# A change to a kernel

A Trainium2 kernel in raw Bass. Each change is traced through the code before it is run; then its result is given, and at the end why.

## The inputs

From the reference program:

~~~python
D_MODEL = 2048
BATCH = 1
SEQ = 256
DEPTH = 1
F32 = jnp.float32
MIX_WIDTH = D_MODEL
N_MIXERS = 4
GROUP_WIDTH = MIX_WIDTH // N_MIXERS
SWA_HEADS = 8
SWA_KV_HEADS = 2
SWA_HEAD_DIM = GROUP_WIDTH // SWA_HEADS
WINDOW = 128
SWA_BLOCK = 128
CONV_CH = GROUP_WIDTH
CONV_WIDTH = 31
MLA_HEADS = 4
MLA_Q_LORA = 512
MLA_KV_LORA = 256
MLA_NOPE = 128
MLA_ROPE = 64
MLA_V = GROUP_WIDTH // MLA_HEADS
MLA_QBLK = 128
ROPE_THETA = 10000.0
SSM_CH = GROUP_WIDTH
SSM_GROUP_IN = 16
SSM_GROUPS = SSM_CH // SSM_GROUP_IN
SSM_STATE = 64
DT_MIN = 0.001
DT_MAX = 0.1
REL_BUCKETS = 32
REL_MAX_DIST = 128
MEM_TOKENS = 256
XA_HEADS = 4
XA_HEAD_DIM = 128
N_EXPERT_GROUPS = 4
EXPERTS_PER_GROUP = 8
N_EXPERTS = N_EXPERT_GROUPS * EXPERTS_PER_GROUP
EXPERT_TOPK = 2
EXPERT_FF = 512
EXPERT_BLOCK = 256
NORM_EPS = 1e-6
NEG_INF = -1e30
IN_WIDTH = sum(IN_SPLITS)
kernel_name = 'hybrid_parallel_heads_hmoe_trunk'
~~~

The reference program's inputs, by name, type and shape:

~~~text
x: float32 [1, 256, 2048]
mem: float32 [1, 256, 2048]
rel_bias: float32 [32, 8]
ln_mix_g: float32 [1, 2048]
w_in: float32 [1, 2048, 3136]
swa_qn_g: float32 [1, 64]
swa_kn_g: float32 [1, 64]
swa_sinks: float32 [1, 8]
conv_dw_w: float32 [1, 31, 512]
conv_dw_b: float32 [1, 512]
conv_ln_g: float32 [1, 512]
conv_ln_b: float32 [1, 512]
conv_pw_w: float32 [1, 512, 512]
conv_pw_b: float32 [1, 512]
mla_qa_g: float32 [1, 512]
mla_kva_g: float32 [1, 256]
mla_wq_b: float32 [1, 512, 768]
mla_wkv_b: float32 [1, 256, 1024]
mla_qn_nope_g: float32 [1, 128]
mla_qn_rope_g: float32 [1, 64]
mla_kn_nope_g: float32 [1, 128]
mla_kn_rope_g: float32 [1, 64]
ssm_a_re: float32 [1, 32, 64]
ssm_a_im: float32 [1, 32, 64]
ssm_log_dt: float32 [1, 32]
ssm_b_re: float32 [1, 32, 64, 16]
ssm_b_im: float32 [1, 32, 64, 16]
ssm_c_re: float32 [1, 32, 16, 64]
ssm_c_im: float32 [1, 32, 16, 64]
ssm_d: float32 [1, 512]
ssm_glu_w: float32 [1, 512, 512]
ssm_glu_b: float32 [1, 512]
mix_out_g: float32 [1, 2048]
w_out: float32 [1, 2048, 2048]
ln_cross_g: float32 [1, 2048]
mem_ln_g: float32 [1, 2048]
xa_wq: float32 [1, 2048, 512]
xa_wk: float32 [1, 2048, 512]
xa_wv: float32 [1, 2048, 512]
xa_qn_g: float32 [1, 128]
xa_kn_g: float32 [1, 128]
xa_wo: float32 [1, 512, 2048]
ln_moe_g: float32 [1, 2048]
moe_w_group: float32 [1, 2048, 4]
moe_b_group: float32 [1, 4]
moe_w_expert: float32 [1, 2048, 32]
moe_b_expert: float32 [1, 32]
moe_w_gate: float32 [1, 32, 2048, 512]
moe_w_up: float32 [1, 32, 2048, 512]
moe_w_down: float32 [1, 32, 512, 2048]
~~~

## The kernel

This version passes the check below. Parts that the changes do not touch are left out, as marked.

~~~python
from contextlib import ExitStack
import numpy as np
import concourse.bass as bass
from concourse import mybir
F32 = mybir.dt.float32
F32R = mybir.dt.float32r
I32 = mybir.dt.int32
U32 = mybir.dt.uint32
ALU = mybir.AluOpType
ACT = mybir.ActivationFunctionType
AX = mybir.AxisListType
P = 128
T = 256
TT = T // P
D = 2048
KD = D // P
GW = 512
GC = GW // P
# ... lines 19 to 21 left out
CONV_W = 31
# ... lines 23 to 82 left out
def task_order():
    t = [f"xT{tt}{q}" for tt in range(TT) for q in range(4)]
    t += ["u0", "u1", "ssmP", "params", "bias", "za0", "ssmB0", "ssmB1", "ssmC0", "ssmC1"]
    t += [f"bu{j}" for j in range(HALF)]
    t += ["za1", "zg0", "zg1", "cq0", "y0"]
# ... lines 88 to 110 left out
IN_COLS = {"u": (2624, 512), "za": (768, 512), "zg": (1280, 512), "cq": (1792, 512), "ckv": (2304, 320),
           "sq": (0, 512), "skv": (512, 256)}
WO_ORDER = (2, 3, 1, 0)
def piece_order():
    w = [(g, q) for g in ("u", "za", "zg", "cq", "ckv", "sq", "skv") for q in range(4)]
# ... lines 116 to 124 left out
LAST_USE = {"u": "u1", "za": "za1", "zg": "zg1", "cq": "cq1", "ckv": "ckv1", "sq": "sq1", "skv": "skv1",
# ... lines 126 to 133 left out
ROW = {}
ROW_SIZE = (("conv_dw_b", 4), ("conv_ln_g", 4), ("conv_ln_b", 4), ("conv_pw_b", 4), ("ssm_glu_b", 4), ("ssm_d", 4),
            ("mix_out_g", 16), ("mla_qn_nope_g", 1), ("mla_kn_nope_g", 1), ("xa_qn_g", 1), ("xa_kn_g", 1),
            ("swa_qn_g", 1), ("swa_kn_g", 1))
NROW = 0
for _n, _w in ROW_SIZE:
    ROW[_n] = NROW
    NROW += _w
TAPS = CONV_W * GC
SEMS = [
    "psum_filled", "psum_drained", "act_order", "dve_order", "pool_order",
    "const_in", "bias_in", "x_in0", "x_in1", "params_in", "ssm_in", "gain_in", "rows_in", "mem_in", "mem1_in",
    "mem_gain_in", "cross_gain_in", "moe_gain_in", "router_in", "dist_out", "band_in",
    "zeroed", "mean_sq", "xn", "step_size", "lam_in", "lam_out", "ssm_lam", "ssm_b", "ssm_c", "scan_done",
    "conv_done", "cq_n", "ckv_n", "mq_n", "mkv_n", "sq_n", "mem_sq", "mem_n", "gelu_in", "gelu_th", "gelu",
# ... lines 149 to 154 left out
def trunk(nc, inp, const_d, bucket_d, out):
    ctx = ExitStack()
    with ctx:
        def sb(name, shape, dt=F32, stack=ctx):
            return stack.enter_context(nc.sbuf_tensor(name, shape, dt))
# ... lines 160 to 175 left out
        PR = sb("param_cols", [P, TAPS + NROW])
        SM = sb("small", [P, 320])
# ... lines 178 to 181 left out
        OT = sb("oT", [P, KD, T], stack=front)
        XN = sb("xn_tok", [P, D], stack=front)
        GB = sb("gain_rows", [P, D], stack=front)
        UT = sb("uT", [P, GC, T], stack=front)
        ZP = sb("z_padded", [P, GC, T + CONV_W - 1], stack=front)
# ... lines 187 to 191 left out
        SQT = sb("sqT", [P, GC, T], stack=front)
# ... lines 193 to 214 left out
        XNO = flat(OT[:, 0:8, :])
        xn_of = [XN[:, :], XNO]
        CKVT = OT[:, 0:2, :]
        KD2 = flat(OT[:, 2:4, :]).rearrange("p (t v n) -> p t v n", t=TT, v=SWA_KV)
        ZG = OT[:, 8:12, :]
        BDm = flat(OT[:, 0:4, :]).rearrange("p (c n) -> p c n", c=2)
        CMm = flat(OT[:, 4:8, :]).rearrange("p (c n) -> p c n", c=2)
        b_raw = flat(OT[:, 12:14, :]).rearrange("p (c n) -> p c n", c=2)
        c_raw = flat(OT[:, 14:16, :]).rearrange("p (c n) -> p c n", c=2)
# ... lines 224 to 226 left out
        SQG = CL[:, :, :, :].rearrange("p a b c -> p (a b c)").rearrange("p (k t) -> p k t", k=GC)
# ... lines 228 to 230 left out
        ZT = ZP[:, :, 0:T]
# ... lines 232 to 240 left out
        WR = flat(OT[:, 12:16, :])[:, 0:KD * 36].rearrange("p (k n) -> p k n", k=KD)
        RT = flat(OT[:, 8:12, :])
# ... lines 243 to 262 left out
        def wait_task(eng, name):
            eng.wait_ge(s["psum_drained"], TASK_NO[name] + 1)
        def wait_filled(eng, name):
            eng.wait_ge(s["psum_filled"], TASK_NO[name] + 1)
        class Steps:
            def __init__(self, eng, order):
                self.eng, self.order, self.count = eng, order, {}
            def sent(self, ins, sem=None):
                sem = sem or self.order
                self.count[sem] = self.count.get(sem, 0) + 1
                ins.then_inc(s[sem], 1)
                return sem, self.count[sem]
            def link(self, ins, sem=None):
                sem, n = self.sent(ins, sem)
                self.eng.wait_ge(s[sem], n)
        def col(name, c=0):
            return PR[:, TAPS + ROW[name] + c:TAPS + ROW[name] + c + 1]
# ... lines 280 to 322 left out
        def _(sp):
# ... lines 324 to 326 left out
            sp.dma_start(GB[:, :], inp["ln_mix_g"].to_broadcast([P, D])).then_inc(s["gain_in"], 16)
            sp.dma_start(X[:, 1, :], inp["x"][0, P:T, :]).then_inc(s["x_in1"], 16)
            for i, key in enumerate(PIECES):
# ... lines 330 to 333 left out
                if key == ("u", 3):
                    for r, name in enumerate(("ssm_a_re", "ssm_a_im")):
                        sp_load(SR[:, r, :], inp[name][0].rearrange("(j g) n -> j (g n)", g=2), "ssm_in")
                    sp_load(SM[0:SSM_TILES, 0:2], inp["ssm_log_dt"][0].rearrange("(j g) -> j g", g=2), "ssm_in")
                    for c, name in enumerate(("ssm_b_re", "ssm_b_im")):
                        sp_load(b_raw[:, c, :].rearrange("p (j i) -> p j i", i=16),
                             inp[name][0].rearrange("(j g) n i -> (g n) j i", g=2), "ssm_in")
                    for c, name in enumerate(("ssm_c_re", "ssm_c_im")):
                        sp_load(c_raw[:, c, 0:256].rearrange("p (j n) -> p j n", j=4),
                             inp[name][0].rearrange("(j g) o n -> (g o) j n", g=8), "ssm_in")
                    sp.wait_ge(s["xn"], 2)
                    wait_filled(sp, "xT03")
                    sp.dma_start(XN[:, :], inp["mem"][0, 0:P, :]).then_inc(s["mem_in"], 16)
                    sp.dma_start(GB[:, :], inp["mem_ln_g"].to_broadcast([P, D])).then_inc(s["mem_gain_in"], 16)
                if key == ("xv", 0):
                    wait_filled(sp, "mT03")
                    sp.dma_start(XN[:, :], inp["mem"][0, P:T, :]).then_inc(s["mem1_in"], 16)
                    sp.wait_ge(s["dist_out"], 16)
                    sp.wait_ge(s["sq_n"], 2)
                    for b in range(2):
                        band = bass.AP(dist_d.tensor, BIAS_W * b, [[1, P], [2 * BIAS_W, 4], [1, 2 * P]])
                        sp.dma_start(BT[:, 4 * b:4 * b + 4, :], band).then_inc(s["band_in"], 16)
                if key == ("wo1", WO_ORDER[1]):
                    wait_filled(sp, "so1")
                    sp.dma_start(GB2, inp["ln_cross_g"].to_broadcast([P, D])).then_inc(s["cross_gain_in"], 16)
                if key == ("xq", 1):
                    wait_filled(sp, "wo31")
                    sp.dma_start(WR[:, :, 0:4], inp["moe_w_group"][0].rearrange("(p k) n -> p k n", k=KD)).then_inc(
                        s["router_in"], 16)
                    sp.dma_start(WR[:, :, 4:36], inp["moe_w_expert"][0].rearrange("(p k) n -> p k n", k=KD)).then_inc(
                        s["router_in"], 16)
            wait_filled(sp, "xo1")
            sp.dma_start(GB[:, :], inp["ln_moe_g"].to_broadcast([P, D])).then_inc(s["moe_gain_in"], 16)
            wait_filled(sp, "co31")
            for g in range(PPE * FIRST):
                j, q, i = g // PPE, g % PPE, g % MOE_RING
                if g == RING:
                    sp.wait_ge(s["tables"], 1)
                if g >= MOE_RING:
                    sp.wait_ge(s["pieces_done"], g - MOE_RING + 1)
                sp.dma_start(shape4(moe_slot(i), q), moe_source(j, q)).then_inc(slot_in[i], 16)
            n_reg = sp.value_load(n_blk[0:1, 0:1], min_val=2, max_val=MAX_BLOCKS - FIRST + 1)
            with sp.Fori(1, n_reg) as i:
                e = sp.value_load(blk_e[0:1, bass.ds(i + (FIRST - 1), 1)], min_val=0, max_val=N_EXP - 1)
                for q in range(PPE):
                    sp.wait_ge(s["pieces_done"], i * PPE + (PPE * (FIRST - 2) + q + 1))
                    sp.dma_start(moe_slot(q).rearrange("p (e k n) -> p e k n", e=1, k=4 if q < 8 else 1),
                                 moe_source(bass.ds(e, 1), q)).then_inc(slot_in[q], 16)
            for tt in range(TT):
                sp.wait_ge(s["added"], n_reg * 2 + (2 * (FIRST - 1) - 1 + tt))
                sp.dma_start(out[0, P * tt:P * tt + P, :], X[:, tt, :]).then_inc(s["stored"], 16)
            sp.wait_ge(s["stored"], 16 * TT)
        @block.gpsimd
        def _(pool):
            st = Steps(pool, "pool_order")
            def load(dst, src, sem):
                pool.dma_start(dst, src).then_inc(s[sem], 16)
            load(VR[0:TAPS, 0:P], inp["conv_dw_w"][0].rearrange("w (k p) -> (w k) p", p=P), "params_in")
            for name, n in ROW_SIZE[:11]:
                load(VR[ROW[name]:ROW[name] + n, P:2 * P], inp[name][0].rearrange("(k p) -> k p", p=P), "params_in")
            for name in ("swa_qn_g", "swa_kn_g"):
                for i in range(2):
                    load(VR[ROW[name]:ROW[name] + 1, P + 64 * i:P + 64 * i + 64], inp[name], "params_in")
            load(VR[0:N_BUCKET, 256:264], inp["rel_bias"], "bias_in")
            load(VR[0:N_BUCKET + 1, 264:264 + BIAS_W], bucket_d, "bias_in")
            o = 0
            for name, n in (("swa_sinks", 8), ("mla_qn_rope_g", 64), ("mla_kn_rope_g", 64), ("moe_b_group", 4),
                            ("moe_b_expert", 32)):
                load(BC[:, o:o + n], inp[name].to_broadcast([P, n]), "rows_in")
                o += n
            load(GK[:, 0:4], inp["mla_qa_g"][0].rearrange("(p k) -> p k", k=4), "rows_in")
            load(GK[:, 4:6], inp["mla_kva_g"][0].rearrange("(p k) -> p k", k=2), "rows_in")
            wait_task(pool, "zg1")
            pool.wait_ge(s["zeroed"], 2)
# ... lines 408 to 421 stand in the diff
            def fill(name, cols=512, parts=P):
                assert TASKS[task[0]] == name, (name, TASKS[task[0]])
                if task[0] >= 8:
                    pe.wait_ge(s["psum_drained"], task[0] - 7)
                task[0] += 1
                return bank[(task[0] - 1) % 8][0:parts, 0:cols]
            def filled(mm):
                mm.then_inc(s["psum_filled"], 1)
            def arrived(key):
                i = PIECE_NO[key]
                pe.wait_ge(slot_in[i % FRONT_RING], 16 * (i // FRONT_RING + 1))
            def transposes(name, ins, parts=P, cols=P):
                b = fill(name, cols=len(ins) * cols, parts=parts)
                for i, a in enumerate(ins):
                    mm = pe.transpose(b[:, cols * i:cols * i + cols], a, ident[0:a.shape[0], 0:a.shape[0]])
                filled(mm)
            def model_transposes(prefix, tt, src):
                v = src.rearrange("p (f k) -> p k f", k=KD)
                for q in range(4):
                    transposes(f"{prefix}{tt}{q}", [v[:, 4 * q + i, :] for i in range(4)])
            def token_major(name, pieces, lhs, tt, n, cols, at=0):
                b = fill(name, cols=cols)
                chunks = [(key, c) for key in pieces for c in range(piece_source(key)[1])]
                for i, (key, c) in enumerate(chunks):
                    if c == 0:
                        arrived(key)
                    mm = pe.matmul(b, lhs(i)[:, P * tt:P * tt + P], piece_view(key)[:, c, at:at + cols],
                                   start=i == 0, stop=i == n - 1)
                filled(mm)
                return mm
            def feature_major(name, pieces, rhs, first, n):
                b = fill(name)
                chunks = [(key, c) for key in pieces for c in range(4)]
                for f in range(2):
                    a = P * (first + f)
                    for i, (key, c) in enumerate(chunks):
                        if c == 0:
                            arrived(key)
                        mm = pe.matmul(b[:, T * f:T * f + T], piece_view(key)[:, c, a:a + P], rhs(i),
                                       start=i == 0, stop=i == n - 1)
                filled(mm)
            def hT(i):
                return HT[:, i, :]
            def b_products(js):
                for j in js:
                    q, jj = j % 4, j // 4
                    b = fill(f"bu{j}")
                    for c in range(2):
                        mm = pe.matmul(b[:, T * c:T * c + T], BL[32 * q:32 * q + 32, c, jj, :],
                                       UT[32 * q:32 * q + 32, jj, :], start=True, stop=True)
                    filled(mm)
# ... lines 473 to 492 left out
            b = fill("params", cols=TAPS + NROW)
            pe.transpose(b[:, 0:TAPS], VR[0:TAPS, 0:P], ident[0:TAPS, 0:TAPS])
            filled(pe.transpose(b[:, TAPS:TAPS + NROW], VR[0:NROW, P:2 * P], ident[0:NROW, 0:NROW]))
            pe.wait_ge(s["bias_in"], 32)
            pe.wait_ge(s["zeroed"], 1)
            filled(pe.matmul(fill("bias", cols=BIAS_W, parts=SWA_H), VR[0:N_BUCKET + 1, 256:264],
                             VR[0:N_BUCKET + 1, 264:264 + BIAS_W], start=True, stop=True))
            za, zg = [("za", q) for q in range(4)], [("zg", q) for q in range(4)]
            feature_major("za0", za, hT, 0, KD)
# ... lines 502 to 509 left out
            feature_major("za1", za, hT, 2, KD)
            feature_major("zg0", zg, hT, 0, KD)
            feature_major("zg1", zg, hT, 2, KD)
# ... lines 513 to 554 left out
            for tt in range(TT):
                transposes(f"sqT{tt}", [SQ[:, tt, P * k:P * k + P] for k in range(GC)])
# ... lines 557 to 583 left out
            latent_scores("ml10", 1, (0, 1))
            latent_scores("ml11", 1, (2, 3))
            def latent_output(n):
                b = fill(f"mo{n}")
                for h in range(MLA_H):
                    for kb in range(n + 1):
                        mm = pe.matmul(b[:, P * h:P * h + P], MKV[:, kb, 256 * h + NOPE:256 * h + 256],
                                       PT[:, 512 * n + P * (h * (n + 1) + kb):512 * n + P * (h * (n + 1) + kb) + P],
                                       start=kb == 0, stop=kb == n)
                filled(mm)
            def window_scores(name, n, places):
                w = P * (n + 1)
                b = fill(name, cols=len(places) * w)
                pe.matmul(b.rearrange("p (h w) -> p h w", w=w), const("flip"),
                          BT[:, places[0]:places[0] + len(places), P * (1 - n):], start=True, stop=False)
                for i, at in enumerate(places):
                    h = HEAD_AT[at]
                    r = slice(64 * (h % 2), 64 * (h % 2) + 64)
                    mm = pe.matmul(b[:, w * i:w * i + w], SQT[r, h // 2, P * n:P * n + P], SKT[r, h // 4, 0:w],
                                   start=False, stop=i == len(places) - 1)
                filled(mm)
            def window_output(n):
                b = fill(f"so{n}")
                for at in range(SWA_H):
                    h = HEAD_AT[at]
                    o = b[64 * (h % 2):64 * (h % 2) + 64, P * (h // 2):P * (h // 2) + P]
                    for kb in range(n + 1):
                        a = P * (at * (n + 1) + kb)
                        mm = pe.matmul(o, SKV[:, kb, P + 64 * (h // 4):P + 64 * (h // 4) + 64], PT[:, a:a + P],
                                       start=kb == 0, stop=kb == n)
                filled(mm)
            def column_sums(name, src):
                b = fill(name, cols=T)
                for k in range(GC):
                    mm = pe.matmul(b, const("ones"), src[:, k, :], start=k == 0, stop=k == GC - 1)
                filled(mm)
            wait_task(pe, "skT")
            pe.wait_ge(s["band_in"], 32)
            window_scores("sl00", 0, range(4))
            window_scores("sl01", 0, range(4, 8))
            memory("xv", 1)
            pe.wait_ge(s["ml_p"], 1)
            transposes("mp0", [L0[:, P * h:P * h + P] for h in range(4)])
            wait_task(pe, "mp0")
            latent_output(0)
            pe.wait_ge(s["ml_p"], 2)
            for i in range(2):
                transposes(f"mp1{i}", [L0[:, 512 * (i + 1) + P * k:512 * (i + 1) + P * k + P] for k in range(4)])
            wait_task(pe, "mp11")
            latent_output(1)
# ... lines 634 to 640 stand in the diff
            memory("xk", 0)
            pe.wait_ge(s["conv_sq"], 1)
            column_sums("cv", SQG)
            pe.wait_ge(s["og_sq"], 1)
            column_sums("gs2", SQ2)
            pe.wait_ge(s["sl_p"], 1)
            for i in range(2):
                transposes(f"sp0{i}", [L1[:, 512 * i + P * k:512 * i + P * k + P] for k in range(4)])
            wait_task(pe, "sp01")
            window_output(0)
            memory("xk", 1)
            pe.wait_ge(s["og_sq"], 2)
            column_sums("gs3", SQ2)
            pe.wait_ge(s["conv_z"], 1)
            for i in range(2):
                feature_major(f"pw{i}", [("pw", 0)], lambda k: ZT[:, k, :], 2 * i, GC)
            pe.wait_ge(s["sl_p"], 2)
            for i in range(4):
                transposes(f"sp1{i}", [L0[:, 512 * i + P * k:512 * i + P * k + P] for k in range(4)])
            wait_task(pe, "sp13")
            window_output(1)
            pe.wait_ge(s["kx_n"], 1)
            for tt in range(TT):
                transposes(f"kxT{tt}", [KX[:, tt, P * h:P * h + P] for h in range(XA_H)])
            pe.wait_ge(s["og_sq"], 3)
            column_sums("gs1", SQG)
            pe.wait_ge(s["og_sq"], 4)
            column_sums("gs0", SQ2)
            for n in range(4):
                for tt in range(TT):
                    b = fill(f"wo{n}{tt}")
                    for q in WO_ORDER:
                        arrived((f"wo{n}", q))
                        if n == 0 and tt == 0:
                            pe.wait_ge(s["og_n"], WO_ORDER.index(q) + 1)
                        for c in range(4):
                            pe.matmul(b, OT[:, 4 * q + c, P * tt:P * tt + P], piece_view((f"wo{n}", q))[:, c, :],
                                      start=q == WO_ORDER[0] and c == 0, stop=False)
                    filled(pe.matmul(b, ident, X[:, tt, 512 * n:512 * n + 512], start=False, stop=True))
            for tt in range(TT):
                pe.wait_ge(s["c_n"], tt + 1)
                model_transposes("cT", tt, xn_of[tt])
                wait_task(pe, f"cT{tt}3")
                token_major(f"xq{tt}", [("xq", q) for q in range(4)], hT, tt, KD, 512)
            for n in range(TT):
                pe.wait_ge(s["qx_n"], n + 1)
                transposes(f"qxT{n}", [QX[:, n, P * h:P * h + P] for h in range(XA_H)])
                wait_task(pe, f"qxT{n}")
                for i in range(2):
                    b = fill(f"xl{n}{i}")
# ... lines 691 to 832 left out
        def _(act):
            st = Steps(act, "act_order")
            task = [0]
            act.dma_start(K[:, :], const_d).then_inc(s["const_in"], 16)
            def drain(name, dst, view=None, cols=512, parts=P, func=ACT.Copy, scale=1.0, bias=None):
# ... lines 838 to 842 left out
                if bias is None:
                    ins = nc.scalar.activation(dst, src, func, scale=scale)
                else:
                    ins = nc.scalar.activation(dst, src, func, bias=bias, scale=scale)
                ins.then_inc(s["psum_drained"], 1)
            def drain_parts(name, parts):
# ... lines 849 to 852 left out
                for i, (dst, src, kw) in enumerate(parts):
                    ins = nc.scalar.activation(dst, src(b), **kw)
                    if i < len(parts) - 1:
                        st.link(ins)
                    else:
                        ins.then_inc(s["psum_drained"], 1)
            def four(n):
                return lambda b: b.rearrange("p (k t) -> p k t", k=n)
            def mean_square(src, junk, at, sem):
                st.link(nc.scalar.activation(junk, src, ACT.Square, scale=float(D) ** -0.5,
                                             accum_out=SM[:, at:at + 1]), sem)
            def memory_square(i):
                for h in range(2):
                    st.link(nc.scalar.activation(flat(KNT[:, :, :]), XN[:, 1024 * h:1024 * h + 1024], ACT.Square,
# ... lines 867 to 872 left out
            def exps(scores, n, w, base, sem):
                for i in range(n):
                    ins = nc.scalar.activation(scores[:, w * i:w * i + w], scores[:, w * i:w * i + w], ACT.Exp,
                                               bias=SM[:, 224 + base + i:225 + base + i],
                                               accum_out=SM[:, 240 + base + i:241 + base + i])
                    st.link(ins, sem if i == n - 1 else None)
# ... lines 879 to 885 left out
            st.link(nc.scalar.activation(SM[0:SSM_TILES, 2:4], SM[0:SSM_TILES, 0:2], ACT.Exp), "step_size")
            act.wait_ge(s["lam_in"], 1)
            st.link(nc.scalar.activation(SR[:, 4, :], SR[:, 2, :], ACT.Exp))
            st.link(nc.scalar.activation(SR[:, 6, :], SR[:, 3, :], ACT.Sin))
            st.link(nc.scalar.activation(SR[:, 7, :], SR[:, 3, :], ACT.Sin, scale=0.5), "lam_out")
# ... lines 891 to 893 left out
            drain("params", PR[:, :], cols=TAPS + NROW)
            drain("bias", DSB, cols=BIAS_W, parts=SWA_H)
            act.wait_ge(s["psum_drained"], TASK_NO["bias"] + 1)
            act.dma_start(dist_d, DSB).then_inc(s["dist_out"], 16)
            act.wait_ge(s["zeroed"], 1)
            drain("za0", ZP[:, 0:2, CONV_W - 1:CONV_W - 1 + T], four(2))
# ... lines 900 to 909 left out
            drain("za1", ZP[:, 2:4, CONV_W - 1:CONV_W - 1 + T], four(2))
            for i in range(2):
                drain(f"zg{i}", ZG[:, 2 * i:2 * i + 2, :], four(2), func=ACT.Tanh, scale=0.5)
            drain("cq0", CQ[:, 0, :])
            drain("y0", OT[:, 12:14, :], four(2))
            drain_states(range(HALF, SSM_TILES))
            drain("cq1", CQ[:, 1, :])
            for tt in range(TT):
                drain(f"ckv{tt}", CKV[:, tt, :], cols=320)
            act.wait_ge(s["psum_drained"], TASK_NO["bias"] + 1)
            for tt in range(TT):
                drain(f"sq{tt}", SQ[:, tt, :])
            act.wait_ge(s["dist_out"], 16)
            for tt in range(TT):
                drain(f"skv{tt}", SKV[:, tt, :], cols=256)
            drain("y1", OT[:, 14:16, :], four(2))
            drain_model("mT", 0)
            act.wait_ge(s["rows_in"], 16 * 7)
            for tt in range(TT):
                drain_parts(f"cqT{tt}", [(CQT[:, k, P * tt:P * tt + P], lambda b, k=k: b[:, P * k:P * k + P],
                                          dict(func=ACT.Copy, scale=GK[:, k:k + 1])) for k in range(4)])
            drain_parts("ckvT", [(CKVT[:, k, :], lambda b, k=k: b[:, T * k:T * k + T],
                                  dict(func=ACT.Copy, scale=GK[:, 4 + k:5 + k])) for k in range(2)])
            act.wait_ge(s["mem1_in"], 16)
            memory_square(1)
            for tt in range(TT):
                for g in range(2):
                    drain(f"mq{tt}{g}", MQ[:, tt, 384 * g:384 * g + 384], cols=384)
            act.wait_ge(s["gelu_in"], 1)
            st.link(nc.scalar.activation(L0[:, 0:1024], L0[:, 0:1024], ACT.Tanh, scale=0.7978845608028654), "gelu_th")
            for tt in range(TT):
                for g in range(2):
                    drain(f"mkv{tt}{g}", MKV[:, tt, 512 * g:512 * g + 512])
            for tt in range(TT):
                drain(f"sqT{tt}", SQT[:, :, P * tt:P * tt + P], four(4), scale=SM[:, 152:153])
            drain("skT", SKT[:, :, :].rearrange("p v (t q) -> p t v q", t=TT),
                  lambda b: b.rearrange("p (t v q) -> p t v q", t=TT, v=SWA_KV), scale=col("swa_kn_g"))
            drain_model("mT", 1)
            drain("xv0", VX[:, 0, :])
            for tt in range(TT):
                drain(f"qnT{tt}", QNT[:, :, P * tt:P * tt + P], four(4), scale=col("mla_qn_nope_g"))
            for tt in range(TT):
                drain(f"qrT{tt}", QRT[0:64, :, P * tt:P * tt + P], four(4), parts=64)
            for tt in range(TT):
                drain(f"knT{tt}", KNT[:, :, P * tt:P * tt + P], four(4), scale=col("mla_kn_nope_g"))
            drain("krT", KRT[0:64, :], cols=T, parts=64)
            mla_scale = float(QK_D) ** -0.5
            drain("ml0", L0[:, 0:512], scale=mla_scale)
            drain("ml10", L0[:, 512:1024], scale=mla_scale)
            drain("ml11", L0[:, 1024:1536], scale=mla_scale)
            drain("sl00", L1[:, 0:512])
            drain("sl01", L1[:, 512:1024])
            act.wait_ge(s["ml_max"], 1)
            exps(L0[:, 0:512], 4, P, 0, "ml_exp")
            act.wait_ge(s["ml_max"], 2)
            exps(L0[:, 512:1536], 4, T, 4, "ml_exp")
            act.wait_ge(s["sink_in"], 1)
            st.link(nc.scalar.activation(SM[:, 256:264], SM[:, 256:264], ACT.Exp))
# ... lines 968 to 974 stand in the diff
            drain("mo1", OT[:, 8:12, P:T], four(4))
            for i in range(2):
                drain_parts(f"glu{i}", [(UT[:, 2 * i + f, :], lambda b, f=f: b[:, T * f:T * f + T],
                                         dict(func=ACT.Tanh, scale=0.5, bias=SM[:, 153 + 2 * i + f:154 + 2 * i + f]))
                                        for f in range(2)])
            drain("cm", RG[:, 0, :], cols=T, scale=1.0 / GW)
            for i in range(4):
                drain(f"sl1{i}", L0[:, 512 * i:512 * i + 512])
            act.wait_ge(s["sink_in"], 2)
            st.link(nc.scalar.activation(SM[:, 264:272], SM[:, 264:272], ACT.Exp))
            exps(L0[:, 0:2048], 8, T, 8, "sl_exp")
            drain("xk0", KX[:, 0, :])
            def root_mean_square(name, dst):
                drain(name, dst, cols=T, func=ACT.Sqrt, scale=1.0 / GW, bias=const("eps"))
            root_mean_square("cv", RG[:, 1, :])
            root_mean_square("gs2", RG2[:, 2, :])
            drain("sp00", PT[:, 0:512])
            drain("sp01", PT[:, 512:1024])
            drain("so0", OT[:, 0:4, 0:P], four(4))
            act.wait_ge(s["conv_y"], 1)
            st.link(nc.scalar.activation(SQG, ZT, ACT.Tanh, scale=0.5), "conv_th")
            drain("xk1", KX[:, 1, :])
            root_mean_square("gs3", RG2[:, 3, :])
            for i in range(2):
                drain_parts(f"pw{i}", [(OT[:, 4 + 2 * i + f, :], lambda b, f=f: b[:, T * f:T * f + T],
                                        dict(func=ACT.Identity, scale=1.0, bias=col("conv_pw_b", 2 * i + f)))
                                       for f in range(2)])
            for i in range(4):
                drain(f"sp1{i}", PT[:, 512 * i:512 * i + 512])
            drain("so1", OT[:, 0:4, P:T], four(4))
            for m in range(2):
                drain(f"kxT{m}", KXT[:, :, P * m:P * m + P], four(4), scale=col("xa_kn_g"))
            root_mean_square("gs1", RG2[:, 1, :])
            root_mean_square("gs0", RG2[:, 0, :])
            for n in range(4):
                for tt in range(TT):
                    drain(f"wo{n}{tt}", X[:, tt, 512 * n:512 * n + 512])
                    if n == 3 and tt == 0:
                        wait_task(act, "wo30")
                        mean_square(X[:, 0, :], xn_of[0], 148, "c_sq")
            for tt in range(TT):
                drain_model("cT", tt)
                if tt == 0:
                    wait_task(act, "wo31")
                    mean_square(X[:, 1, :], xn_of[1], 149, "c_sq")
                drain(f"xq{tt}", QX[:, tt, :])
            for n in range(TT):
                drain(f"qxT{n}", QXT[:, :, P * n:P * n + P], four(4), scale=col("xa_qn_g"))
                for i in range(2):
                    drain(f"xl{n}{i}", XL[:, n, 2 * i:2 * i + 2, :], four(2), scale=float(P) ** -0.5)
            for n in range(TT):
# ... lines 1026 to 1042 left out
            st.link(nc.scalar.activation(RB[:, 0:8], RB[:, 0:8], ACT.Exp))
            st.link(nc.scalar.activation(RB[:, 8:10], RB[:, 8:10], ACT.Exp), "g_exp")
# ... lines 1045 to 1079 left out
        def _(dve):
            st = Steps(dve, "dve_order")
            link = st.link
            v = nc.vector
            def bc(ap, shape):
                return ap.to_broadcast(shape)
# ... lines 1086 to 1098 left out
            def head_norm(src, tmp, r, d, sem=None):
# ... lines 1100 to 1104 left out
                link(v.tensor_tensor(src, src, bc(SM[:, 176:176 + r].unsqueeze(2), [P, r, d]), ALU.mult), sem)
# ... lines 1106 to 1118 left out
            dt = bc(SM[0:SSM_TILES, 2:4].unsqueeze(2), [SSM_TILES, 2, 64])
# ... lines 1120 to 1131 left out
            link(v.memset(VR[N_BUCKET:N_BUCKET + 1, 256:264], 1.0), "zeroed")
            link(v.memset(ZP[:, :, 0:CONV_W - 1], 0.0), "zeroed")
# ... lines 1134 to 1153 left out
            for c in range(2):
                shape = [P, 4, 2, 64]
                out4 = CMm[:, c, :].rearrange("p (j g n) -> p j g n", j=4, g=2)
                link(v.tensor_tensor(out4, bc(c_raw[:, c, 0:256].rearrange("p (j n) -> p j n", j=4).unsqueeze(2), shape),
                                     bc(const("cmask").rearrange("p (g n) -> p g n", g=2).unsqueeze(1), shape),
# ... lines 1159 to 1164 left out
            complex_product((bt[0], bt[1]), (b_raw[:, 0, 0:256].rearrange("p (j i) -> p j i", i=16),
                                             b_raw[:, 1, 0:256].rearrange("p (j i) -> p j i", i=16)),
                            (bc(fac_r.unsqueeze(2), bs), bc(fac_i.unsqueeze(2), bs)), bt[2], bs)
# ... lines 1168 to 1172 left out
            for c, lam in enumerate((lam_r, lam_i)):
                link(v.tensor_copy(PW[:, c, :, 0:1], lam.unsqueeze(2)))
# ... lines 1175 to 1180 left out
            for at, power in ((80, 0), (112, SCAN_L - 1)):
                a = SM[:, at:at + 32].rearrange("p (c j) -> p c j", c=2)
                link(v.tensor_copy(a[:, 0, :].unsqueeze(2), PW[:, 1, :, power:power + 1]))
                link(v.tensor_scalar(a[:, 1, :], a[:, 0, :], -1.0, None, ALU.mult))
                signed.append(a)
            def scan_half(half):
                tiles = slice(HALF * half, HALF * half + HALF)
                def step(dst, src, power, sign, t1, t2, shape):
                    re = bc(PW[:, 0, tiles, power].unsqueeze(1).unsqueeze(3), shape)
                    im = bc(sign[:, :, tiles].unsqueeze(3), shape)
# ... lines 1191 to 1202 left out
                for dst, src, power, op in ((0, 0, 0, ALU.add), (0, 1, 1, ALU.subtract), (1, 1, 0, ALU.add),
                                            (1, 0, 1, ALU.add)):
                    link(v.tensor_tensor(t, bc(PW[:, power, tiles, 0:n].unsqueeze(2), sh),
# ... lines 1206 to 1216 left out
            memory_norm(0)
            wait_task(dve, f"bu{SSM_TILES - 1}")
            scan_half(1)
            wait_task(dve, "cq1")
            head_norm(CQ, APT, TT, 512, "cq_n")
            wait_task(dve, "ckv1")
            head_norm(CKV[:, :, 0:256], APT, TT, 256, "ckv_n")
            def rope(x, heads, TMP):
                sh = [P, TT, heads, 32]
                cos, sin = (bc(const(n).rearrange("p (t f) -> p t f", t=TT).unsqueeze(2), sh) for n in ("cos", "sin"))
                a, b, c, d = (TMP[:, 256 * i:256 * i + 64 * heads].rearrange("p (t h f) -> p t h f", t=TT, h=heads)
                              for i in range(4))
                x1, x2 = x[:, :, :, 0:32], x[:, :, :, 32:64]
                link(v.tensor_tensor(a, x1, cos, ALU.mult))
                link(v.tensor_tensor(b, x2, sin, ALU.mult))
                link(v.tensor_tensor(c, x1, sin, ALU.mult))
                link(v.tensor_tensor(d, x2, cos, ALU.mult))
                link(v.tensor_tensor(x1, a, b, ALU.subtract))
                return v.tensor_tensor(x2, c, d, ALU.add)
            dve.wait_ge(s["rows_in"], 16 * 7)
            kr = CKV[:, :, 256:320]
            head_norm(kr, APT, TT, 64)
            link(v.tensor_tensor(kr, kr, bc(BC[:, 72:136].unsqueeze(1), [P, TT, 64]), ALU.mult))
            link(rope(kr.unsqueeze(2), 1, APT))
            wait_task(dve, "sq1")
            link(v.tensor_scalar(SM[:, 152:153], col("swa_qn_g"), float(SWA_D) ** -0.5, None, ALU.mult))
            link(v.tensor_scalar(SM[:, 153:157], PR[:, TAPS + ROW["ssm_glu_b"]:TAPS + ROW["ssm_glu_b"] + 4], 0.5, None,
                                 ALU.mult))
            head_norm(flat(SQ[:, :, :]).rearrange("p (r n) -> p r n", n=SWA_D), APT, TT * SWA_H, SWA_D, "sq_n")
            wait_task(dve, "skv1")
            keys = SKV[:, :, 0:128].rearrange("p t (v n) -> p t v n", v=SWA_KV)
            ks = [P, TT, SWA_KV, SWA_D]
            kt = APT[:, 0:256].rearrange("p (t v n) -> p t v n", t=TT, v=SWA_KV)
            link(v.tensor_tensor(kt, keys, keys, ALU.mult))
            link(v.tensor_reduce(SM[:, 160:164].rearrange("p (t v) -> p t v", t=TT), kt, AX.X, ALU.add))
            link(v.tensor_scalar(SM[:, 160:164], SM[:, 160:164], 1.0 / SWA_D, EPS, ALU.mult, ALU.add))
            rsqrt(4)
            link(v.tensor_tensor(kt, keys, bc(SM[:, 176:180].rearrange("p (t v) -> p t v", t=TT).unsqueeze(3), ks),
                                 ALU.mult))
            link(v.tensor_copy(flat(OT[:, 2:4, :]).rearrange("p (r d n) -> p r d n", d=2, n=SWA_D),
                               bc(APT[:, 0:256].rearrange("p (r n) -> p r n", n=SWA_D).unsqueeze(2),
                                  [P, TT * SWA_KV, 2, SWA_D])), "sq_n")
            wait_task(dve, "y1")
            yo = OT[:, 12:16, :]
            for k in range(GC):
                link(v.scalar_tensor_tensor(yo[:, k, :], UT[:, k, :], col("ssm_d", k), yo[:, k, :], ALU.mult, ALU.add))
            g1 = L0[:, 0:1024].rearrange("p (k t) -> p k t", k=GC)
            link(v.tensor_tensor(g1, yo, yo, ALU.mult))
            link(v.tensor_scalar(g1, g1, 0.044715, 1.0, ALU.mult, ALU.add))
            link(v.tensor_tensor(g1, g1, yo, ALU.mult), "gelu_in")
            memory_norm(1)
            dve.wait_ge(s["gelu_th"], 1)
            link(v.tensor_scalar(g1, g1, 0.5, 0.5, ALU.mult, ALU.add))
            link(v.tensor_tensor(yo, yo, g1, ALU.mult), "gelu")
            wait_task(dve, "mq11")
            q8 = flat(MQ).rearrange("p (r n) -> p r n", n=QK_D)
            head_norm(q8[:, :, 0:NOPE], L0, TT * MLA_H, NOPE)
            qr = q8[:, :, NOPE:QK_D]
            head_norm(qr, L0, TT * MLA_H, ROPE)
            link(v.tensor_tensor(qr, qr, bc(BC[:, 8:72].unsqueeze(1), [P, TT * MLA_H, ROPE]), ALU.mult))
            link(rope(MQ.rearrange("p t (h n) -> p t h n", n=QK_D)[:, :, :, NOPE:QK_D], MLA_H, L0), "mq_n")
            wait_task(dve, "mkv11")
            head_norm(flat(MKV).rearrange("p (r n) -> p r n", n=256)[:, :, 0:NOPE], L0, TT * MLA_H, NOPE, "mkv_n")
            def row_maximum(scores, n, w, base, sem, sink=None):
                m, neg = SM[:, 208:208 + n], SM[:, 224 + base:224 + base + n]
                link(v.tensor_reduce(m, scores.rearrange("p (h w) -> p h w", w=w), AX.X, ALU.max))
                if sink is not None:
                    link(v.tensor_tensor(m.rearrange("p (b i) -> p b i", b=2), m.rearrange("p (b i) -> p b i", b=2),
                                         sink, ALU.max))
                link(v.tensor_scalar(neg, m, -1.0, None, ALU.mult), sem)
            def normalise(scores, n, w, base, sem):
                sums = SM[:, 240 + base:240 + base + n]
                link(v.reciprocal(sums, sums))
                p3 = scores.rearrange("p (h w) -> p h w", w=w)
                link(v.tensor_tensor(p3, p3, bc(sums.unsqueeze(2), [P, n, w]), ALU.mult), sem)
            wait_task(dve, "ml11")
            for n, scores in ((0, L0[:, 0:512]), (1, L0[:, 512:1536])):
                w = P * (n + 1)
                p3 = scores.rearrange("p (h w) -> p h w", w=w)
                mask = const("causal")[:, P * (1 - n):]
                link(v.tensor_tensor(p3, p3, bc(mask.unsqueeze(1), [P, MLA_H, w]), ALU.add))
                row_maximum(scores, MLA_H, w, 4 * n, "ml_max")
            sink = BC[:, 0:8].rearrange("p (i b) -> p b i", b=2)
            def window_maximum(n, scores):
                row_maximum(scores, SWA_H, P * (n + 1), 8 * n, "sl_max", sink=sink)
                link(v.tensor_tensor(SM[:, 256 + 8 * n:264 + 8 * n].rearrange("p (b i) -> p b i", b=2), sink,
                                     SM[:, 224 + 8 * n:232 + 8 * n].rearrange("p (b i) -> p b i", b=2), ALU.add),
                     "sink_in")
            def window_normalise(n, scores):
                dve.wait_ge(s["sl_exp"], n + 1)
                sums = SM[:, 240 + 8 * n:248 + 8 * n]
                link(v.tensor_tensor(sums, sums, SM[:, 256 + 8 * n:264 + 8 * n], ALU.add))
                normalise(scores, SWA_H, P * (n + 1), 8 * n, "sl_p")
            for n, scores in ((0, L0[:, 0:512]), (1, L0[:, 512:1536])):
                dve.wait_ge(s["ml_exp"], n + 1)
                normalise(scores, MLA_H, P * (n + 1), 4 * n, "ml_p")
            wait_task(dve, "sl01")
            window_maximum(0, L1[:, 0:1024])
            window_normalise(0, L1[:, 0:1024])
            wait_task(dve, "glu1")
            link(v.tensor_scalar(UT[:, :, :], UT[:, :, :], 0.5, 0.5, ALU.mult, ALU.add))
            link(v.tensor_tensor(yo, yo, UT[:, :, :], ALU.mult), "glu_o")
            def group_square(g, squares):
                o = OT[:, 4 * g:4 * g + 4, :]
                link(v.tensor_tensor(squares, o, o, ALU.mult), "og_sq")
            def group_scale(g):
                o = OT[:, 4 * g:4 * g + 4, :]
                wait_task(dve, f"gs{g}")
                link(v.reciprocal(RG2[:, g, :], RG2[:, g, :]))
                for k in range(GC):
                    link(v.scalar_tensor_tensor(o[:, k, :], o[:, k, :], col("mix_out_g", 4 * g + k), RG2[:, g, :],
                                                ALU.mult, ALU.mult), "og_n" if k == GC - 1 else None)
            oc = OT[:, 4:8, :]
            wait_task(dve, "cm")
            link(v.tensor_tensor(oc, oc, bc(RG[:, 0, :].unsqueeze(1), [P, GC, T]), ALU.subtract))
# ... lines 1332 to 1337 left out
            link(v.tensor_tensor(oc, oc, bc(RG[:, 1, :].unsqueeze(1), [P, GC, T]), ALU.mult))
            for k in range(GC):
                link(v.tensor_scalar(ZT[:, k, :], oc[:, k, :], col("conv_ln_g", k), col("conv_ln_b", k), ALU.mult,
                                     ALU.add), "conv_y" if k == GC - 1 else None)
# ... lines 1342 to 1378 left out
            link(v.tensor_tensor(RL, RL, bc(BC[:, 136:172].unsqueeze(1), [P, TT, 36]), ALU.add))
# ... lines 1380 to 1391 left out
            def first_max(x, n, top, which, one_hot):
                t = take(TT, n)
                link(v.tensor_reduce(top, x, AX.X, ALU.max))
                link(v.tensor_tensor(t, x, bc(top.unsqueeze(2), [P, TT, n]), ALU.is_equal))
                link(v.tensor_scalar(t, t, -far, far, ALU.mult, ALU.add))
                link(v.tensor_tensor(t, t, bc(numbers[:, 0:n].unsqueeze(1), [P, TT, n]), ALU.add))
                link(v.tensor_reduce(which, t, AX.X, ALU.min))
                link(v.tensor_tensor(one_hot, bc(numbers[:, 0:n].unsqueeze(1), [P, TT, n]),
                                     bc(which.unsqueeze(2), [P, TT, n]), ALU.is_equal))
            g_top, g_at, g_hot = take(TT), take(TT), take(TT, N_GROUPS)
            first_max(RL[:, :, 0:4], N_GROUPS, g_top, g_at, g_hot)
            link(v.tensor_tensor(RB[:, 0:8].rearrange("p (t n) -> p t n", t=TT), RL[:, :, 0:4],
                                 bc(g_top.unsqueeze(2), [P, TT, N_GROUPS]), ALU.subtract), "g_max")
            in_g = take(TT, N_GROUPS, PER_GROUP)
            shape = [P, TT, N_GROUPS, PER_GROUP]
            link(v.tensor_tensor(in_g, RL[:, :, 4:36].rearrange("p t (g e) -> p t g e", g=N_GROUPS),
                                 bc(g_hot.unsqueeze(3), shape), ALU.mult))
# ... lines 1409 to 1420 left out
            for k in range(2):
                e_at = take(TT)
                link(v.scalar_tensor_tensor(e_at, g_at, float(PER_GROUP), ats[k], ALU.mult, ALU.add))
                link(v.tensor_tensor(marks[k], bc(numbers.unsqueeze(1), [P, TT, N_EXP]),
                                     bc(e_at.unsqueeze(2), [P, TT, N_EXP]), ALU.is_equal))
# ... lines 1426 to 1436 left out
            link(v.tensor_tensor(t, marks[1], bc(w2.unsqueeze(2), [P, TT, N_EXP]), ALU.mult))
            link(v.tensor_tensor(wgt[:, :, :], marks[0], bc(w1.unsqueeze(2), [P, TT, N_EXP]), ALU.mult))
# ... lines 1439 to 1485 left out
            def add(b, tt):
                dve.wait_ge(s["mixed"], tally(b, 2, tt + 1))
                for c in range(COLS):
                    x = X[:, tt, 512 * c:512 * c + 512]
                    ins = v.tensor_tensor(x, x, mix[c][:, :], ALU.add)
                ins.then_inc(s["added"], 1)
# ... lines 1492 to 1520 left out
_INS = ['x', 'mem', 'rel_bias', 'ln_mix_g', 'w_in', 'swa_qn_g', 'swa_kn_g', 'swa_sinks', 'conv_dw_w', 'conv_dw_b',
# ... lines 1522 to 1543 left out
~~~

## The check

Each version is built for the chip and then run in the instruction-level simulator with its race detector on. The run must end, and the outputs must be finite and agree with the reference within bounds. A version can fail by a data race, a semaphore race, a deadlock, NaN or inf, wrong values, a read of memory that it has not written, or a refusal by the build. The simulator fills memory that was never written with NaN and refuses most reads of bytes that still belong to an earlier tile.

## Change 1, to the kernel above

~~~diff
--- before.py
+++ after.py
@@ -408,14 +408,16 @@
             za = ZP[:, :, CONV_W - 1:]
             st.link(nc.gpsimd.tensor_scalar(ZG, ZG, 0.5, 0.5, ALU.mult, ALU.add))
             st.link(nc.gpsimd.tensor_tensor(za, za, ZG, ALU.mult))
-            acc, product = OT[:, 4:8, :], ZG
+            acc = OT[:, 4:8, :]
             for w in range(CONV_W):
-                tap = PR[:, GC * w:GC * w + GC].unsqueeze(2).to_broadcast([P, GC, T])
-                st.link(nc.gpsimd.tensor_tensor(product if w else acc, ZP[:, :, w:w + T], tap, ALU.mult))
-                if w:
-                    st.link(nc.gpsimd.tensor_tensor(acc, acc, product, ALU.add))
-            bias = PR[:, TAPS + ROW["conv_dw_b"]:TAPS + ROW["conv_dw_b"] + GC].unsqueeze(2).to_broadcast([P, GC, T])
-            st.link(nc.gpsimd.tensor_tensor(acc, acc, bias, ALU.add), "conv_done")
+                for c in range(GC):
+                    z, tap = ZP[:, c, w:w + T], PR[:, GC * w + c:GC * w + c + 1]
+                    if w == 0:
+                        ins = nc.gpsimd.tensor_scalar(acc[:, c, :], z, tap, col("conv_dw_b", c), ALU.mult, ALU.add)
+                    else:
+                        pool.wait_ge(s["conv_done"], GC * (w - 1) + c + 1)
+                        ins = nc.gpsimd.scalar_tensor_tensor(acc[:, c, :], z, tap, acc[:, c, :], ALU.mult, ALU.add)
+                    ins.then_inc(s["conv_done"], 1)
         @block.tensor
         def _(pe):
             task = [0]
@@ -634,7 +636,7 @@
             pe.wait_ge(s["gelu"], 1)
             for i in range(2):
                 feature_major(f"glu{i}", [("glu", 0)], lambda k: OT[:, 12 + k, :], 2 * i, GC)
-            pe.wait_ge(s["conv_done"], 1)
+            pe.wait_ge(s["conv_done"], GC * CONV_W)
             column_sums("cm", OT[:, 4:8, :])
             for i in range(4):
                 window_scores(f"sl1{i}", 1, (2 * i, 2 * i + 1))
@@ -968,7 +970,7 @@
             exps(L1[:, 0:1024], 8, P, 0, "sl_exp")
             drain("xv1", VX[:, 1, :])
             drain("mp0", PT[:, 0:512])
-            act.wait_ge(s["conv_done"], 1)
+            act.wait_ge(s["conv_done"], GC * CONV_W)
             drain("mo0", OT[:, 8:12, 0:P], four(4))
             drain("mp10", PT[:, 512:1024])
             drain("mp11", PT[:, 1024:1536])
~~~

### Trace

1. The diff, hunk by hunk.
- Hunk 1 (GpSimd queue): the whole-tile multiply into `product` (`ZG`, `OT[:, 8:12, :]`) and add into `acc` (`OT[:, 4:8, :]`) are replaced by 124 per-chunk instructions: `tensor_scalar` for w = 0 with the bias folded in, `scalar_tensor_tensor` for w = 1..30. It touches `ZP`, `PR`, `acc`, `conv_done`, and drops the `pool_order` links of the loop.
- Hunk 2 (TensorE): the wait before `column_sums("cm", OT[:, 4:8, :])` goes from 1 to `GC * CONV_W`.
- Hunk 3 (ScalarE): the wait before `drain("mo0", OT[:, 8:12, 0:P], four(4))` goes from 1 to `GC * CONV_W`.

2. Counts on `conv_done`. GC = 512 // 128 = 4 and CONV_W = 31, so the loop issues 124 instructions, each with `ins.then_inc(s["conv_done"], 1)`. Instruction number n = 4w + c + 1.
- w = 0: n = 1..4, no wait.
- w = 1, c = 0: waits for 4·0 + 0 + 1 = 1, the instruction (0, 0) that wrote `acc[:, 0, :]`. c = 3 waits for 4.
- w = 15, c = 2: n = 63, waits for 4·14 + 3 = 59, which is 4·14 + 2 + 1, instruction (14, 2).
- w = 30, c = 3: n = 124, waits for 4·29 + 4 = 120, instruction (29, 3).
Every wait names a value four below its own number, reached by instructions already issued, so no wait can stall for ever. The final value is 124, equal to both outside waits.

3. Can a wait be met by different increments? At (1, 0) the wait for 1 stands while instructions 1 to 4 may all be in flight. All increments come from the one GpSimd queue. The Trainium skill, "PSUM — Partial Sum Buffer", states that the ScalarE, VectorE and GpSimd queues are strict FIFO, and an increment attached to an instruction fires on its completion. Each instruction spans all 128 partitions, so each Q7 core handles its 16 partitions of instruction 1 before those of instruction 2, and an instruction completes only when all eight cores are done. The value k therefore means the first k instructions finished. No other printed line increments `conv_done`.

4. Read-after-write on `acc`. Instruction (w, c) reads and writes `acc[:, c, :]`, last written by (w−1, c), and the wait of step 2 names exactly that writer. The three instructions in between touch other chunks: `OT[:, 4+c', :]`, disjoint 1 KiB ranges per partition. Their shared operands `ZP` and `PR` are only read. The hazard of one core reading another core's partitions does not arise, since partition p of the output depends on partition p of the inputs alone.

5. Neighbours before the loop. The four w = 0 instructions have no wait of their own. They read `ZP`, written by `st.link(nc.gpsimd.tensor_tensor(za, za, ZG, ALU.mult))`; `link` waits on `pool_order` after sending, so that write is complete. The left pad `ZP[:, :, 0:30]` comes from `v.memset(ZP[:, :, 0:CONV_W - 1], 0.0)`, covered by `pool.wait_ge(s["zeroed"], 2)`. `PR` comes from `drain("params", PR[:, :], ...)`, which precedes `zg1` in the task order, covered by `wait_task(pool, "zg1")`. The bias columns are now read at w = 0 instead of at the end, still behind that wait. `acc` aliases `CMm`; its first write stands at the same point as before, behind `wait_task(pool, "zg1")`, and the readers of `CMm` (`ssmC0`, `ssmC1`) come before `zg1` in `task_order`.

6. Waits that go with the removed block. The removed links were GpSimd waiting on `pool_order` and one wait on `conv_done` after the bias add. No printed line of another engine waits on `pool_order`. After the loop the GpSimd block ends, as the diff's context shows `@block.tensor` next. ScalarE's drain of `mo0` overwrites `OT[:, 8:12, 0:P]`, which is `ZG`; its last GpSimd read is now the `za` multiply, long complete at 124. VectorE reads `oc = OT[:, 4:8, :]` after `wait_task(dve, "cm")`, which follows TensorE's wait for 124, and writes `ZT` (inside `ZP`) later still, so the last reads of `ZP` are ordered before it.

7. Shapes, indices and values. `ZP` is [128, 4, 286]; `ZP[:, c, w:w + T]` at w = 30 ends at 286, in range. `PR[:, 4w + c]` reaches column 123, below TAPS = 124. The load `"w (k p) -> (w k) p"` puts tap w of chunk k in row 4w + k, which the transpose turns into column 4w + k: a match. `col("conv_dw_b", c)` is column 124 + 0 + c. The result is z₀·tap₀ + bias, then z_w·tap_w + acc: the same sum with the bias added first, a difference of fp32 rounding only. `acc` is fully written at w = 0 before any read.

8. Legality on the engine. All operands are fp32 in SBUF starting at partition 0, so the bar on PSUM for GpSimd is met, and the two pointer scalars share a dtype. Two forms are new to this engine. The first is `nc.gpsimd.tensor_scalar` with two [128, 1] pointer scalars; the existing call `tensor_scalar(ZG, ZG, 0.5, 0.5, ...)` shows the opcode on GpSimd with immediates only. The second is `nc.gpsimd.scalar_tensor_tensor`. Does GpSimd run it? Every such call in the passing code is on `v = nc.vector` (the `ssm_d` and `mix_out_g` lines). The Trainium skill, "VectorE: DVE Perf Modes", names `scalar_tensor_tensor` only among the two-input instructions whose start partitions the compiler back end checks. The Trainium skill, "GPSIMD Engine Reference", says each Q7 finds the entry for an opcode in a function table, and the operations it names are `tensor_tensor`, `tensor_reduce`, `iota`, `memset`, `tensor_copy`, DMA and collectives; this fused form is not among them. The passing code spends two GpSimd instructions and a scratch `product` per tap after the first, which is the shape a kernel takes when the fused form is unavailable there. The Trainium skill does not say outright that the instruction is refused, so this suspicion stays open and no printed line closes it.

9. Weighing. Counts, ordering, indices and arithmetic close in steps 2 to 7. The one open matter is step 8: 120 `scalar_tensor_tensor` instructions placed on GpSimd, an opcode attested only for VectorE. If the engine check rejects it, that happens at the build for the chip, on every schedule and before any simulation, so it ranks above the residual chance of a semaphore complaint at `pool.wait_ge(s["conv_done"], 1)`, which step 3 closes by FIFO order. If the opcode is accepted, the version passes, its riskiest access being the in-place update of `acc[:, c, :]`, closed by `pool.wait_ge(s["conv_done"], GC * (w - 1) + c + 1)`. The forecast is a refusal by the build.

Verdict before the run: the build refuses it (chance of passing: 27 in 100).

### Result

The version was refused by the build.

~~~text
ValueError: I-1089: Engine Pool is invalid for TensorScalarPtr instruction. Must be DVE. A scalar_tensor_tensor runs only on the Vector engine (DVE), and the compiler refuses the program. Use nc.vector.scalar_tensor_tensor
  line 1543, in kernel: trunk(nc, args, *fixed, out)
  line 386, in trunk: @block.gpsimd
  line 419, in _: ins = nc.gpsimd.scalar_tensor_tensor(acc[:, c, :], z, tap, acc[:, c, :], ALU.mult, ALU.add)
~~~

## Trying a fix

Step 8 found this fault. Line 419 in the message is the fused call for `w` from 1 to 30, issued on `nc.gpsimd`, and the message allows that form only on DVE. A repair that stays on Pool has to supply the multiply and the add in forms Pool accepts; this one keeps the chunks separate.

~~~diff
--- before.py
+++ after.py
@@ -411,11 +411,16 @@
             acc = OT[:, 4:8, :]
             for w in range(CONV_W):
+                products = []
                 for c in range(GC):
                     z, tap = ZP[:, c, w:w + T], PR[:, GC * w + c:GC * w + c + 1]
                     if w == 0:
                         ins = nc.gpsimd.tensor_scalar(acc[:, c, :], z, tap, col("conv_dw_b", c), ALU.mult, ALU.add)
+                        ins.then_inc(s["conv_done"], 1)
                     else:
                         pool.wait_ge(s["conv_done"], GC * (w - 1) + c + 1)
-                        ins = nc.gpsimd.scalar_tensor_tensor(acc[:, c, :], z, tap, acc[:, c, :], ALU.mult, ALU.add)
+                        products.append(st.sent(nc.gpsimd.tensor_scalar(ZG[:, c, :], z, tap, None, ALU.mult)))
+                for c, (sem, n) in enumerate(products):
+                    pool.wait_ge(s[sem], n)
+                    ins = nc.gpsimd.tensor_tensor(acc[:, c, :], acc[:, c, :], ZG[:, c, :], ALU.add)
                     ins.then_inc(s["conv_done"], 1)
         @block.tensor
~~~

The `w == 0` calls with pointer scalars stood before line 419 and raised nothing, so the split multiply should build. Each add waits for its product, and each new product waits for the add that last read its `ZG` chunk. `conv_done` still ends at 4 + 120 = 124. The new risk is a partial count on `pool_order` or `conv_done` with later increments in flight; queue order covers it. A later build check of pointer scalars on Pool weighs less. Chance of passing: 84 in 100.

The patched version passed the check.

The run confirms that the split pair builds and that the partial counts on `conv_done` and `pool_order` pass; the patched version was not run on a chip. It cures the fault for the check and keeps the per-chunk waits and the folded bias, but gives up the fusion: 244 instructions, with `ZG` as scratch again. "Each new product waits for the add" is false at w = 1: there it waits for the w = 0 `tensor_scalar`.

## Why change 1 failed

The rule that decides the case comes from the message: a `scalar_tensor_tensor` runs only on the Vector engine. Before the change the convolution loop never met it: its instructions on GpSimd were all `tensor_tensor`, with `product` as scratch between the multiply and the add, and the printed `scalar_tensor_tensor` calls were all on `v = nc.vector`.

On a chip. The build refuses this version, so no program exists and nothing reaches a chip.

The trace in hindsight. Step 8 decided it, by inference: it left the doubt open, and the message settles it. Its list of the `scalar_tensor_tensor` calls is short by one: the call that writes `e_at` is printed too, also on `v`, and of the left-out lines nothing can be said. The counts of step 2 recompute (1, 4, 59, 120, 124). Step 5 rested on left-out lines for the readers of `CMm`, taking them from the task names `ssmC0`, `ssmC1`; step 6 could check waits of other engines on `pool_order` in the printed lines only. The patched version ran `nc.gpsimd.tensor_scalar` with pointer scalars and the `conv_done` waits on GpSimd, and both passed, in keeping with steps 2 and 3.

To carry over. When a change fuses a multiply and an add into `scalar_tensor_tensor`, check the engine it is issued on: the build accepts it only on `nc.vector`, although `tensor_scalar` and `tensor_tensor` stand on `nc.gpsimd` in passing code.
